# A change to a kernel

A Trainium2 kernel in raw Bass. Each change is traced through the code before it is run; then its result is given, and at the end why.

## The inputs

From the reference program:

~~~python
D_MODEL = 2048
BATCH = 1
SEQ = 256
DEPTH = 1
GRID_W = 64
CTX_LEN = 256
EPS = 1e-6
RWKV_HEADS = 16
RWKV_HEAD = 64
RWKV_DIM = RWKV_HEADS * RWKV_HEAD
DECAY_LORA = 96
AAA_LORA = 96
GATE_LORA = 256
N_DIR = 2
DECAY_SCALE = math.exp(-0.5)
LNX_EPS = 64e-5
MLA_HEADS = 16
Q_LORA = 512
KV_LORA = 512
QK_NOPE = 128
QK_ROPE = 64
V_HEAD = 128
ROPE_THETA = 10000.0
ATTN_SCALE = (QK_NOPE + QK_ROPE) ** -0.5
Q_BLOCK = 128
D_FF = 5632
CONV_W = 3
N_BRANCH = 2
RWKV_IN = 3 * RWKV_DIM + N_DIR * DECAY_LORA + N_DIR * AAA_LORA + GATE_LORA
MLA_IN = Q_LORA + KV_LORA + QK_ROPE
GATE_IN = N_BRANCH * D_MODEL
D_IN = RWKV_IN + MLA_IN + GATE_IN
RWKV_SPLITS = [RWKV_DIM, 2 * RWKV_DIM, 3 * RWKV_DIM,
               3 * RWKV_DIM + N_DIR * DECAY_LORA,
               3 * RWKV_DIM + N_DIR * (DECAY_LORA + AAA_LORA)]
DEPTH_2 = 2
D_POOL = D_MODEL // 2
D_ATTN = D_MODEL // 2
D_MIX = D_POOL + D_ATTN
POOL_WINDOWS = (2, 4, 8, 16)
N_POOL_GROUPS = len(POOL_WINDOWS)
O_POOL_V = 0
def setup_inputs(seed=0):
    out = dict(first_inputs(seed))
    for name, value in second_inputs(seed + 1).items():
        if name != "x":
            out[name + "_2"] = value
    return out
def setup_inputs(seed=0):
    import zlib
    import numpy as np
    out = dict(_drawn_inputs(seed))
    spreads = {}
    factors = {'norm_mix_pre': 4.66,
     'norm_mix_post': 8.0,
     'norm_ffn_pre': 6.715,
     'norm_ffn_post': 8.0,
     'rwkv_k_k': 46.211,
     'rwkv_k_a': 6.018,
     'rwkv_lnx_w': 38.494,
     'rwkv_lnx_b': 37.079,
     'mla_q_norm': 8.0,
     'mla_kv_norm': 8.0,
     'gate_b': 8.0,
     'ffn_conv_b': 8.0,
     'norm_w_2': 4.159,
     'pool_scale_2': 6.495,
     'q_norm_w_2': 8.0,
     'k_norm_w_2': 8.0,
     'lambda_q1_2': 3.711,
     'lambda_k1_2': 23.709,
     'lambda_k2_2': 7.969,
     'subln_w_2': 42.324}
    for name, (base, spread) in spreads.items():
        noise = np.random.default_rng([zlib.crc32(name.encode()), seed]).standard_normal(out[name].shape)
        drawn = base * np.exp(spread * noise) if base else spread * noise
        out[name] = __import__('jax').numpy.asarray(drawn.astype(out[name].dtype))
    for name, factor in factors.items():
        out[name] = (out[name] * factor).astype(out[name].dtype)
    return out
~~~

## The kernel

This version passes the check below. Parts that the changes do not touch are left out, as marked.

~~~python
from contextlib import ExitStack
import numpy as np
import concourse.bass as bass
from concourse import mybir
F32 = mybir.dt.float32
F32R = mybir.dt.float32r
ACT = mybir.ActivationFunctionType
ALU = mybir.AluOpType
AX = mybir.AxisListType
P = 128
D = 2048
DC = D // P
TOK = 256
T2 = 2 * TOK
N = 512
# ... lines 16 to 30 left out
LA = 3
ADA_RAW = 3
ADA_HEAD = 8
HALF = D // 2
PHASES = [("ckv", 1, 16, 4, 3), ("kpe", 1, 16, 1, 0), ("cq", 1, 16, 4, 3), ("mla", 8, 8, 7, 7),
          ("kv", 4, 16, 4, 3), ("r", 2, 16, 4, 3), ("lora", 1, 16, 4, 3), ("gl", 1, 16, 2, 1),
          ("rwkv", 8, 0, 0, 0), ("gate", 8, 16, 4, 3), ("rproj", 4, 8, 4, 3), ("mproj", 4, 16, 4, 3),
          ("wout", 4, 16, 4, 3), ("ffn0", 1, 32, 8, 6), ("ffn", 10, 48, 8, 18), ("ffn1", 1, 16, 0, 12)]
# ... lines 39 to 46 left out
        c, b, d = c + n * nc_, b + n * nb, d + n * nd
    return chunk, block, done
C0, B0, D1 = _bases()
# ... lines 50 to 56 stand in the diff
       ("conv_w0", 44), ("conv_w1", 44), ("conv_w2", 44), ("conv_b", 44), ("q_norm", 4), ("kv_norm", 4),
       ("mu", 30), ("b_ada_2", 96), ("norm_2", 32), ("pool_scale", 16), ("qn_2", 2), ("kn_2", 2),
       ("subln", 2), ("lambda", 8)]
# ... lines 60 to 64 left out
CONST = [("ident", 128), ("ones", 128), ("bones", 128), ("bmean", 128), ("sel", 8), ("eps", 2), ("one", 1),
# ... lines 66 to 98 left out
    put("eps", np.tile(np.array([[EPS, LNX_EPS]], np.float32), (P, 1)))
# ... lines 100 to 129 left out
def head_constants():
    c = np.zeros((P, HCOLS), np.float32)
    half, row = np.arange(P) // 64, np.arange(P) % 32
# ... lines 133 to 138 left out
def at(labels, label, it=0, base=0):
    return base + it * len(labels) + labels.index(label) + 1
# ... lines 141 to 147 left out
def build(nc, A, out):
    ctx = ExitStack()
    with ctx:
# ... lines 151 to 153 left out
        def sb(name, shape, kb, dt=F32):
            return nc.alloc_sbuf_tensor_at(name, shape, dt, offset=SBUF0 + int(kb * 1024))
        psum = ctx.enter_context(nc.psum_tensor("psum", [P, 8, 512], F32))
        PS = [psum[:, i, :] for i in range(8)]
# ... lines 158 to 175 left out
        D0 = 70
# ... lines 177 to 188 left out
        oT = sb("oT", [P, 16, TOK], D0 + 90)
# ... lines 190 to 209 left out
        cond_l = sb("cond_l", [P, 2, D], D0 + 121.75)
        junk_l = sb("junk_l", [P, 2, HALF], D0 + 113.75)
# ... lines 212 to 242 left out
        fin = sb("fin", [P, 2, TOK], D0 + 114)
# ... lines 244 to 246 left out
        yacc = sb("yacc", [P, TOK], D0 + 120)
# ... lines 248 to 255 left out
        y_all = sb("y_all", [P, 9, TOK], D0 + 128)
        g_rwkv = sb("g_rwkv", [P, DC, TOK], D0 + 0)
        g_mla = sb("g_mla", [P, DC, TOK], D0 + 32)
        yhi = sb("yhi", [P, 8, TOK], D0 + 64, F32R)
        ylo = sb("ylo", [P, 8, TOK], D0 + 72, F32R)
        ohi = sb("ohi", [P, DC, TOK], D0 + 16, F32R)
        olo = sb("olo", [P, DC, TOK], D0 + 48, F32R)
        mrg = sb("mrg", [P, DC, TOK], D0 + 105.75)
        mhi = sb("mhi", [P, DC, TOK], D0 + 0, F32R)
        mlo = sb("mlo", [P, DC, TOK], D0 + 32, F32R)
# ... lines 266 to 284 left out
        nsq6 = sb("nsq6", [P, 2, T2], D0 + 84)
        nrs6 = sb("nrs6", [P, T2], D0 + 80)
        mix = sb("mix", [P, DC, T2], D0 + 64)
# ... lines 288 to 293 stand in the diff
        sq2 = sb("sq2", [P, 4, T2], D0 + 120)
        rope2 = sb("rope2", [P, 2, TOK], D0 + 128)
        rs2 = sb("rs2", [P, T2], D0 + 130)
# ... lines 297 to 305 left out
        def C(name, a=0, b=None):
            w = dict(CONST)[name]
            return con[:, COFF[name] + a:COFF[name] + (w if b is None else b)]
        def H(name, rows=slice(0, P)):
# ... lines 310 to 314 left out
        ident, ones, bones, bmean, rot = C("ident"), C("ones"), C("bones"), C("bmean"), C("rot")
# ... lines 316 to 336 left out
        cond_in2 = sem("cond_in2")
# ... lines 338 to 366 left out
        rw_pe = sem("rw_pe")
        rw_act = sem("rw_act")
        rw_dve = sem("rw_dve")
        def scan_steps(*more):
            return [f"Z{d}{i}" for i in range(1, 7) for d in range(2)] + list(more)
        FIRST_PE = ["kn", "w0", "w1", "a0", "a1", "kx", "al0"]
        FIRST_ACT = ["sq", "kn", "nx", "w0", "w1", "a0", "a1", "E0", "E1", "dc"]
        FIRST_DVE = ["rc", "L0", "L1", "kd", "kk", "bt", "abk0", "abk1", "rs", "I0"]
        RW_PE = ["be0", "trv", "al1", "B01", "ta0", "B11", "X01", "Y01", "tb0", "X11", "Y11", "be1"]
# ... lines 376 to 380 left out
        RW_ACT = ["v", "ta0", "X01", "Y01", "tb0", "X11", "Y11", "sq", "X02", "Y02", "tk0", "X12", "Y12", "sd", "kn"]
        RW_ACT += ["ta1", "X03", "Y03", "w0", "X13", "Y13", "tb1", "w1", "a0", "nx", "X04", "Y04", "tk1", "X14", "Y14", "a1", "E0", "P10"]
        RW_ACT += ["P11", "Y05", "Y15", "gs", "E1", "WU0", "WU1", "yc", "dc"]
        RW_DVE = ["I1", "B01", "B11", "ar0", "B02", "B12", "ce", "ar1", "B03", "B13", "rc", "out", "L0", "B04", "B14", "L1", "kd"]
        RW_DVE += ["B05", "B15", "kk", "bv", "bt", "abk0", "W0", "W1", "abk1", "GH0", "Q", "GH1"] + scan_steps("I0", "rs")
        LAST_PE, LAST_ACT, LAST_DVE = ["mn", "vr"], ["sd"], ["ce", "out"]
        RW_END = len(FIRST_DVE) + 8 * len(RW_DVE) + len(LAST_DVE)
        SCAN = [[0, 1, 2, 3, 4, 5, 6, 7], [3, 2, 1, 0, 7, 6, 5, 4]]
        s_hi = sem("s_hi")
        s_lo = sem("s_lo")
        mg_done = sem("mg_done")
# ... lines 392 to 403 left out
        x2_in = sem("x2_in")
# ... lines 405 to 410 left out
        sg_done = sem("sg_done")
        at_pe = [sem(f"at_pe{l}") for l in range(2)]
        at_act = [sem(f"at_act{l}") for l in range(2)]
        at_dve = [sem(f"at_dve{l}") for l in range(2)]
# ... lines 415 to 425 left out
        AT_PE, AT_ACT, AT_DVE = [[], []], [[], []], [[], []]
# ... lines 427 to 463 left out
        def _(sp):
            def seg(view, c0, lc0, nch):
                for r in range(nch // 2):
                    lc = lc0 + 2 * r
                    src = view(r)
                    c = c0 + lc
                    if not isinstance(c, int) or c >= 2 * RAW:
                        sp.wait_ge(w_lo, c - 2 * RAW + 2)
                    slot = (lc // 2) % RAW
                    sp.dma_start(raw[:, slot, :, 0:src.shape[2]], src).then_inc(raw_in[slot], 16)
# ... lines 474 to 548 left out
        def _(pool):
            for i in range(4):
                pool.dma_start(xT[:, 4 * i:4 * i + 4, :], A["xT"][:, 4 * i:4 * i + 4, :]).then_inc(xT_in[i], 16)
            def reduce_in(n0, n1):
                for m in range(n0 // 2, n1 // 2):
                    if m >= 2:
                        pool.wait_ge(red_done, 2 * m - 2)
                    pool.dma_start(red_raw[m % 2][:, :], A["w_adaT"][m // 2 * P:m // 2 * P + P, m % 2 * HALF:m % 2 * HALF + HALF]).then_inc(red_in[m % 2], 16)
# ... lines 557 to 564 left out
            pool.dma_start(o_keep, oT[:, :, :]).then_inc(o_saved, 16)
# ... lines 566 to 593 left out
            pool.wait_ge(red_done, RED_EARLY)
# ... lines 595 to 612 left out
            def pair(it, snap, last):
# ... lines 614 to 617 left out
                pool.wait_ge(rw_dve, it * len(RW_DVE) + len(FIRST_DVE))
# ... lines 619 to 633 left out
                pool.wait_ge(rw_dve, at(RW_DVE, "bv", it, len(FIRST_DVE)))
# ... lines 635 to 644 left out
            pool.wait_ge(rw_dve, len(FIRST_DVE) + 8 * len(RW_DVE))
# ... lines 646 to 649 left out
            pool.wait_ge(rw_dve, RW_END)
            pool.dma_start(oT[:, :, :], o_keep).then_inc(o_in, 16)
            pool.wait_ge(ada_used, 8 * (ADA_HEAD + 24))
            reduce_in(RED_EARLY, RED_EARLY + 4)
# ... lines 654 to 665 stand in the diff
            pool.dma_start(hcon[:, :], A["hconsts"]).then_inc(hcon_in, 16)
            pool.wait_ge(hcon_in, 16)
            pool.wait_ge(crow_in, 16)
            for l in range(2):
# ... lines 670 to 678 left out
                pool.wait_ge(at_dve[l], 2 * len(AT_DVE[l]))
                pool.dma_start(xall[:, :, :], x2_keep).then_inc(x2_in, 16)
                pool.wait_ge(x2_in, 16 * l + 16)
        @block.tensor
        def _(pe):
# ... lines 684 to 702 left out
            def seg(c0, lc0, nch, b0, nblk, product, each=True, ready=None, between=None, parts=None):
                for k in range(nch):
                    slot = (lc0 + k) % HL
                    pe.wait_ge(w_lo, c0 + lc0 + k + 1)
                    if ready is not None:
                        pe.wait_ge(n_lo, ready + k + 1)
                    if parts and k % parts[1] == 0:
                        pe.wait_ge(s_lo, parts[0] + k // parts[1] + 1)
                    for m in range(nblk):
                        if k == 0 and callable(each):
                            each(m)
                        elif k == 0 and each:
                            pe.wait_ge(blk_free, b0 + m - 3)
                        pairs, dst, first = product(m, k, slot)
                        for i, (l, r) in enumerate(pairs):
                            mm = pe.matmul(dst, l, r, start=(k == 0 and i == 0 and first), stop=(k == nch - 1 and i == 2),
                                           skip_group_check=True)
                        if k == nch - 1 and m < nblk - 1:
                            mm.then_inc(blk_done, 1)
                    mm.then_inc(w_used, 1)
                    if between:
                        between(k)
            def rows(xhi, xlo, T, bank=0):
                def product(m, k, slot):
                    wh, wl = whi[:, slot, m * P:m * P + P], wlo[:, slot, m * P:m * P + P]
                    return [(wh, xhi(k)), (wh, xlo(k)), (wl, xhi(k))], PS[bank + m][:, 0:T], True
                return product
            h2 = rows(lambda k: hhi[:, :, k, :], lambda k: hlo[:, :, k, :], T2)
            h1 = rows(lambda k: hhi[:, 1, k, :], lambda k: hlo[:, 1, k, :], TOK)
            def total(n, j, of, src, bank=5, squares=None):
# ... lines 733 to 736 left out
                pe.matmul(PS[bank][:, 0:src.shape[-1]], ones, src, start=(j == 0), stop=(j == of - 1)).then_inc(n_mm, 1)
# ... lines 738 to 898 left out
            for it in range(8):
# ... lines 900 to 1095 left out
                for i in range(4, 8):
                    for d in range(2):
                        c = SCAN[d][i] - 4
# ... lines 1099 to 1110 stand in the diff
                for it in range(4):
                    seg(C0[name] + it * n, 0, n, B0[name] + it * 4, 4, x_, parts=(split, 4))
            def out_steps(g):
                for m in range(4):
                    total(WO, 4 * g + m, DC, nsqw[:, g % 2, m, :], 5, g + 1)
            for it in range(4):
                seg(C0["wout"] + it * 16, 0, 16, B0["wout"] + it * 4, 4, rows(lambda k: mhi[:, k, :], lambda k: mlo[:, k, :], TOK), parts=(6, 4),
                    between=lambda k: k == 12 and it > 0 and out_steps(it - 1))
# ... lines 1119 to 1121 left out
            f1 = rows(lambda k: fhi[:, k, :], lambda k: flo[:, k, :], TOK)
            f1_up = rows(lambda k: fhi[:, k, :], lambda k: flo[:, k, :], TOK, 4)
            ud = [rows(lambda k: uhi[:, k, :], lambda k: ulo[:, k, :], TOK, b) for b in (4, 0)]
# ... lines 1125 to 1132 left out
            for it in range(10):
                c, b = C0["ffn"] + it * 48, B0["ffn"] + it * 8
                seg(c, 0, 16, b, 4, f1, False, between=lambda k: k == 3 and pe.wait_ge(blk_free, b))
                down(c, 16, it, b)
                seg(c, 32, 16, b + 4, 4, f1_up, lambda m: pe.wait_ge(dn_free, it * 16 + 8 + m + 1),
                    between=lambda k: k == 3 and pe.wait_ge(dn_free, it * 16 + 16))
# ... lines 1139 to 1150 left out
            for l in range(2):
# ... lines 1152 to 1155 left out
                T = T2 if l == 0 else TOK
                t0 = T2 - T
# ... lines 1158 to 1181 left out
                def heads(it):
                    c, b0 = C0[f"qkv{'ab'[it]}{l}"], B0[f"qkv{'ab'[it]}{l}"]
                    def norms(k):
                        if k == 4:
# ... lines 1186 to 1188 left out
                            else:
                                pe.wait_ge(at_dve[l], len(AT_DVE[l]))
                        for b in {4: (0, 1, 2), 8: (3, 4, 5), 12: (6, 7)}.get(k, ()):
                            pe.wait_ge(blk_free, b0 + b + 1)
                            if b >= 3:
                                pe.wait_ge(at_dve[l], at(AT_DVE[l], f"t{b - 3}", it))
# ... lines 1195 to 1204 left out
                def attention(it, k):
                    def spread(i):
# ... lines 1207 to 1209 left out
                        if i >= 4:
                            pe.wait_ge(at_dve[l], at(AT_DVE[l], f"f{QK_HEADS[i - 4]}", it))
                        done(pe.matmul(PS[4 + i % 4][:, ts], H("spread_k" if b >= 4 else "spread_q", rows_), rs2[rows_, ts], start=True, stop=True,
                                       tile_position=(32 * (b % 4), 0)))
                    def scores(u):
                        h, t = units[u]
                        if u == 0:
                            pe.wait_ge(at_dve[l], at(AT_DVE[l], "f7", it))
# ... lines 1218 to 1224 left out
                    def turn(u):
                        pe.wait_ge(at_dve[l], at(AT_DVE[l], f"a{u}", it))
# ... lines 1227 to 1238 left out
                    if k in HEADS_AT[l]:
                        j = 4 * HEADS_AT[l].index(k)
                        pe.wait_ge(at_dve[l], at(AT_DVE[l], "rc", it))
# ... lines 1242 to 1249 left out
                    if k == SUMS_AT[l]:
                        pe.wait_ge(at_act[l], at(AT_ACT[l], "o3", it))
                        for h in range(4):
                            mm = pe.matmul(PS[4][32 * h:32 * h + 32, t0:T2], H("sum_o"), qk[:, h, t0:T2], start=True, stop=True, tile_position=(0, 32 * h))
                        done(mm)
                    if k == SPREAD_AT[l]:
                        pe.wait_ge(at_dve[l], at(AT_DVE[l], "rco", it))
                        for h in range(4):
                            rows_ = slice(32 * h, 32 * h + 32)
                            done(pe.matmul(PS[4 + h][:, t0:T2], H("spread_o", rows_), rs2[rows_, t0:T2], start=True, stop=True, tile_position=(32 * h, 0)))
                def gates(name, it):
                    for j in range(2):
                        seg(C0[f"{name}{l}"] + j * 16, 0, 16, B0[f"{name}{l}"] + j * 4, 4, hl, between=lambda k: attention(it, 16 * j + k))
                seg(C0[f"poolv{l}"], 0, 16, B0[f"poolv{l}"], 4, hl, ready=(2 + l) * DC + 8)
                seg(C0[f"poolv{l}"] + 16, 0, 16, B0[f"poolv{l}"] + 4, 4, hl, between=lambda k: pooled(0, k))
                heads(0)
                gates("poolg", 0)
# ... lines 1267 to 1273 stand in the diff
        def _(act):
            own = Own(act, act_own)
            def hi(c0, lcs, width=N):
                for lc in lcs:
                    c = c0 + lc
                    if lc % 2 == 0:
                        act.wait_ge(raw_in[(lc // 2) % RAW], 2 * c0 + 16 * (lc // 8 + 1))
                    if not isinstance(c, int) or c >= HL:
                        act.wait_ge(w_used, c - HL + 1)
                    act.activation(whi[:, lc % HL, 0:width], raw[:, (lc // 2) % RAW, lc % 2, 0:width], ACT.Copy).then_inc(w_hi, 1)
            def ada_take(g):
                act.wait_ge(ada_used, g * 8 + 8)
                act.activation(ada_sb[:, :], PS[4][:, 0:256], ACT.Copy).then_inc(ada_out, 1)
# ... lines 1287 to 1292 left out
            def square(n, j, src, dst):
                if j >= 2:
                    act.wait_ge(n_mm, M0[n] + j - 1)
                act.activation(dst, src, ACT.Square).then_inc(n_sq, 1)
            def root(n, dst, bank, width, steps=None):
                act.wait_ge(n_mm, M0[n + 1] if steps is None else M0[n] + steps)
                act.activation(dst, PS[bank][:, 0:dst.shape[-1]], ACT.Sqrt, bias=C("eps", 0, 1), scale=1.0 / width).then_inc(n_std, 1)
            def split(n, T, buf, dst):
                for k in range(n):
                    act.wait_ge(n_f32, nf[0] + 1)
                    act.activation(dst(k), like(buf[:, 1 + na[0] % 2, 0:T], dst(k)), ACT.Copy).then_inc(n_hi, 1)
                    na[0] += 1
                    nf[0] += 1
            def shifted_split(T, buf, shift, dst, after, width=N, then=None):
                for k in range(DC):
# ... lines 1308 to 1320 left out
                    act.activation(dst(k), like(f, dst(k)), ACT.Copy).then_inc(n_hi, 1)
# ... lines 1322 to 1346 left out
            for m in range(4):
                block_done(c + 16, D1["ckv"], m, 4)
                act.activation(ckv[:, m, :], PS[m][:, :], ACT.Copy).then_inc(blk_free, 1)
# ... lines 1350 to 1353 left out
            act.activation(kpe[:, :], PS[4][:, :], ACT.Copy).then_inc(blk_free, 1)
# ... lines 1355 to 1492 left out
            def first_done(ins, label):
                assert FIRST_ACT[first_n[0]] == label, label
                first_n[0] += 1
                ins.then_inc(rw_act, 1)
            fp = lambda n: act.wait_ge(rw_pe, at(FIRST_PE, n))
            fd = lambda n: act.wait_ge(rw_dve, at(FIRST_DVE, n))
# ... lines 1499 to 1506 left out
            for it in range(8):
                pe_at = lambda n: act.wait_ge(rw_pe, at(RW_PE, n, it, len(FIRST_PE)))
                dve_at = lambda n: act.wait_ge(rw_dve, at(RW_DVE, n, it, len(FIRST_DVE)))
# ... lines 1510 to 1512 left out
                def done(ins, label):
                    assert RW_ACT[step[0]] == label, (RW_ACT[step[0]], label)
                    step[0] += 1
                    ins.then_inc(rw_act, 1)
# ... lines 1517 to 1574 left out
                done(act.activation(gsb[:, :], PS[5][:, 0:TOK], ACT.Copy), "gs")
                decays(done, 1, dve_at)
                solved(0)
                solved(1)
                ada_take(it * 3 + ADA_HEAD + 2)
                pe_at("YZ")
# ... lines 1581 to 1620 stand in the diff
                    block_done(c + 16, D1["wout"] + it * 3, m, 4)
                    act.activation(wo[:, 4 * it + m, :], PS[m][:, 0:TOK], ACT.Copy).then_inc(blk_free, 1)
            out_squares(3)
# ... lines 1624 to 1629 left out
            def gate_out(c_end, d0):
                for m in range(4):
                    block_done(c_end, d0, m, 4)
                    act.activation(gpad[:, m, 1:TOK + 1], PS[m][:, 0:TOK], ACT.Copy).then_inc(blk_free, 1)
            def gelu(g, c):
                hi(c, range(16 + LA, 20 + LA))
                for m in range(4):
                    act.wait_ge(cv_done, g * 4 + m + 1)
                    act.activation(ge[:, m, :], ge[:, m, :], ACT.Gelu_apprx_tanh, bias=Vd("conv_b", g * 4 + m)).then_inc(ge_done, 1)
                    hi(c, range(20 + 2 * m + LA, 22 + 2 * m + LA))
            def u_split(b):
                for m in range(4):
                    act.wait_ge(blk_free, b + m + 1)
                    act.activation(uhi[:, m, :], ge[:, m, :], ACT.Copy).then_inc(u_hi, 1)
# ... lines 1644 to 1685 left out
            for l in range(2):
# ... lines 1687 to 1691 left out
                T = T2 if l == 0 else TOK
                t0 = T2 - T
# ... lines 1694 to 1696 left out
                for it in range(2):
                    c = C0[f"poolv{l}"] + it * 16
                    hi(c, range(LA if it else LA + 14, 16 + LA))
                    for m in range(4):
# ... lines 1701 to 1703 left out
                        if l == 0:
                            act.activation(xp[:, m, :, 16:16 + TOK], PS[m][:, :].rearrange("p (s t) -> p s t", t=TOK), ACT.Copy).then_inc(blk_free, 1)
                        else:
                            act.activation(xp[:, m, 1, 16:16 + TOK], PS[m][:, 0:TOK], ACT.Copy).then_inc(blk_free, 1)
                def done(ins):
                    ins.then_inc(at_act[l], 1)
                def heads(it):
# ... lines 1711 to 1718 left out
                    for i in range(3):
# ... lines 1720 to 1723 left out
                        else:
                            if l:
                                act.wait_ge(at_dve[l], at(AT_DVE[l], "z", it))
# ... lines 1727 to 1735 left out
                        for m in range(4):
                            block_done(c + 16 * i + 16, d0 + 3 * i, m, 4)
                            ts = slice(t0 if i == 0 else 0, T2)
                            dst = qk[:, 4 * i + m, ts] if i < 2 else v2[:, m, :]
                            act.activation(dst, PS[m][:, 0:dst.shape[1]], ACT.Copy).then_inc(blk_free, 1)
# ... lines 1741 to 1743 left out
                def attention(it, k):
# ... lines 1745 to 1750 left out
                    for u in units_at(l, k, 2):
                        nk = 2 if units[u][1] < 2 else 4
                        act.wait_ge(at_pe[l], at(AT_PE[l], f"T{u}", it))
                        done(act.activation(aTs[:, u % 2, 0:nk, :], PS[6][:, 0:nk * P].rearrange("p (k q) -> p k q", q=P), ACT.Copy))
                    for u in units_at(l, k, 0):
                        nk = TOK if units[u][1] < 2 else T2
                        act.wait_ge(at_dve[l], at(AT_DVE[l], f"mx{u}", it))
# ... lines 1758 to 1760 left out
                        act.activation(pr[:, i, 0, 0:nk], PS[4][:, 0:nk], ACT.Exp, bias=smx2[:, s + 2:s + 3], scale=DIFF_SCALE,
                                       accum_out=smx2[:, s + 4:s + 5])
                        done(act.activation(pr[:, i, 1, 0:nk], PS[5][:, 0:nk], ACT.Exp, bias=smx2[:, s + 3:s + 4], scale=DIFF_SCALE,
                                            accum_out=smx2[:, s + 5:s + 6]))
                    if k == SUMS_AT[l]:
                        act.wait_ge(at_pe[l], at(AT_PE[l], "no", it))
                        done(act.activation(rs2[:, t0:T2], PS[4][:, t0:T2], ACT.Sqrt, bias=C("eps", 0, 1), scale=1.0 / P))
                def gates(name, it):
                    for k in range(32):
# ... lines 1770 to 1775 stand in the diff
                            if n >= 4:
                                act.wait_ge(sg_done, n - 3)
                            act.activation(stmp[:, m, 0:T], PS[m][:, 0:T], ACT.Silu).then_inc(blk_free, 1)
                        attention(it, k)
                heads(0)
# ... lines 1781 to 1800 stand in the diff
        def _(dve):
            own = Own(dve, dve_own)
            def lo(c0, lcs, width=N):
                for lc in lcs:
                    dve.wait_ge(w_hi, c0 + lc + 1)
                    dve.tensor_tensor(wlo[:, lc % HL, 0:width], raw[:, (lc // 2) % RAW, lc % 2, 0:width],
                                      whi[:, lc % HL, 0:width].bitcast(F32), ALU.subtract).then_inc(w_lo, 1)
# ... lines 1808 to 1816 left out
            def ada_bias(g, mod, bias, n):
                dve.wait_ge(ada_fin, g + 1)
                dve.tensor_tensor(mod[:, bass.ds(n, 4), :], PS[4][:, 256:264].rearrange("p (m j) -> p m j", j=2),
                                  Vd(bias, n, 4).unsqueeze(2).to_broadcast([P, 4, 2]), ALU.add).then_inc(mod_ready, 1)
# ... lines 1821 to 1829 left out
            def rest(T, buf, dst, upto_):
                while rest.n < upto_:
# ... lines 1832 to 1834 left out
                    dve.tensor_tensor(d[0], like(buf[:, d[2], 0:T], d[0]), d[1].bitcast(F32), ALU.subtract).then_inc(n_lo, 1)
                    rest.n += 1
            rest.n, rest.dst = 0, {}
            def modulated(T, src, buf, rs, hi_of, lo_of, after, width=N, first=None):
                for k in range(DC):
# ... lines 1840 to 1846 left out
                    dve.tensor_tensor(buf[:, i % 2, 0:T], src(k), rs[:, 0:T], ALU.mult).then_inc(n_tt, 1)
# ... lines 1848 to 1853 left out
            def gained(n, T, src, buf, rs, g, hi_of, lo_of):
                for k in range(n):
# ... lines 1856 to 1860 left out
                    dve.scalar_tensor_tensor(buf[:, 1 + i % 2, 0:T], src(k), g(k), rs[:, 0:T], ALU.mult, ALU.mult).then_inc(n_f32, 1)
# ... lines 1862 to 1953 left out
            def shift(m, mu, n, dst, latents=False):
                s = slice(1, 2) if latents else slice(0, 2)
                dve.wait_ge(blk_free, n[0])
                src = pad[:, m, s, :]
# ... lines 1958 to 1962 left out
            def lo_reduced(c, cond, junk, n, skip=0, width=N, after=N):
                for i in range(skip, 16):
                    lo(c, (LA + i,), after if LA + i >= 16 else width)
                    for _ in range((i - skip + 1) * n // (16 - skip) - (i - skip) * n // (16 - skip)):
                        reduced(lo_reduced.n, cond, junk)
                        lo_reduced.n += 1
# ... lines 1969 to 2101 left out
            for it in range(8):
                step = [0]
                pe_at = lambda n: dve.wait_ge(rw_pe, at(RW_PE, n, it, len(FIRST_PE)))
                act_at = lambda n: dve.wait_ge(rw_act, at(RW_ACT, n, it, len(FIRST_ACT)))
                def done(ins, label):
                    assert RW_DVE[step[0]] == label, (RW_DVE[step[0]], label)
                    step[0] += 1
                    ins.then_inc(rw_dve, 1)
                    dve.wait_ge(rw_dve, at(RW_DVE, label, it, len(FIRST_DVE)))
# ... lines 2111 to 2183 left out
                    else:
                        inverse_step(own.then if i < 6 else lambda ins: done(ins, "I0"), 0, i - 2)
                scaled_r(done)
# ... lines 2187 to 2218 stand in the diff
                    TT(mrg[:, n, :], PS[m][:, 0:TOK].unsqueeze(1), g_rwkv[:, n, :], ALU.mult).then_inc(blk_free, 1)
# ... lines 2220 to 2226 stand in the diff
                    TT(g_mla[:, n, :], PS[m][:, 0:TOK].unsqueeze(1), g_mla[:, n, :], ALU.mult).then_inc(blk_free, 1)
                    dve.wait_ge(blk_free, B0["mproj"] + it * 4 + m + 1)
                    t = TT(mrg[:, n, :], mrg[:, n, :], g_mla[:, n, :], ALU.add)
# ... lines 2230 to 2239 stand in the diff
                rs = nrs3
                norm_scale(n, nrs3[:, :])
                if ready:
                    ready()
                for k in range(DC):
                    if k % 4 == 0:
                        own.then(TT(src[:, k:k + 4, :], src[:, k:k + 4, :], rs[:, 0:TOK].unsqueeze(1).to_broadcast([P, 4, TOK]), ALU.mult))
                    STT(dst(k), src[:, k, :], cf[:, k:k + 1], x1[:, k, :], ALU.mult, ALU.add).then_inc(x1_done, 1)
# ... lines 2248 to 2264 left out
            def gated(c_end, d0, g):
# ... lines 2266 to 2269 left out
                for m in range(4):
                    dve.wait_ge(u_hi, g * 4 + m + 1)
                    TT(ulo[:, m, :], ge[:, m, :], uhi[:, m, :].bitcast(F32), ALU.subtract).then_inc(u_lo, 1)
# ... lines 2273 to 2306 left out
            dve.wait_ge(red_done, RED_ALL)
            for l in range(2):
# ... lines 2309 to 2323 left out
                T = T2 if l == 0 else TOK
                t0 = T2 - T
# ... lines 2326 to 2348 left out
                def pooled(it, g):
                    dve.wait_ge(pw_mm, 4 * l + it * 2 + g + 1)
                    for j in range(2):
                        k = it * 4 + g * 2 + j
                        TS(mix[:, k, t0:T2], PS[5 + j][:, 0:T], V("pool_scale", 8 * l + k), None, ALU.mult).then_inc(pm_done, 1)
# ... lines 2354 to 2358 left out
                def done(ins, label, it):
                    ins.then_inc(at_dve[l], 1)
                    dve.wait_ge(at_dve[l], at(AT_DVE[l], label, it))
# ... lines 2362 to 2396 left out
                def attention(it, k):
# ... lines 2398 to 2422 left out
                    if k == SUMS_AT[l] + 1:
                        dve.wait_ge(at_act[l], at(AT_ACT[l], "rto", it))
                        done(dve.reciprocal(rs2[:, t0:T2], rs2[:, t0:T2]), "rco", it)
                    if k == SPREAD_AT[l]:
                        for h in range(4):
                            n = it * 4 + 8 + h
                            dve.wait_ge(at_pe[l], at(AT_PE[l], f"co{h}", it))
                            done(STT(mix[:, n, t0:T2], mix[:, n, t0:T2], sub2[:, l:l + 1], PS[4 + h][:, t0:T2], ALU.mult, ALU.mult), f"fo{h}", it)
                def gates(name, it):
                    def gated(j):
                        for m in range(4):
                            dve.wait_ge(blk_free, B0[f"{name}{l}"] + j * 4 + m + 1)
                            n = it * 8 + j * 4 + m
                            TT(mix[:, n, t0:T2], mix[:, n, t0:T2], stmp[:, m, 0:T], ALU.mult).then_inc(sg_done, 1)
                    for k in range(32):
                        lo(C0[f"{name}{l}"] + 16 * (k // 16), (LA + k % 16,))
# ... lines 2439 to 2444 stand in the diff
                    lo(C0[f"poolv{l}"] + 16, (LA + i,))
                    pool_steps(0, i)
                heads(0)
                dve.wait_ge(pm_done, 8 * l + 8)
                gates("poolg", 0)
# ... lines 2450 to 2465 stand in the diff
                        gate = lambda j: mod2[:, bass.ds(it * 4 + 48 * l + 32 + m, 1), j:j + 1].rearrange("p a b -> p (a b)")
                        if l == 0:
                            own.then(STT(xall[:, n, 0:TOK], PS[m][:, 0:TOK].unsqueeze(1), gate(1), xall[:, n, 0:TOK], ALU.mult, ALU.add))
                        STT(xall[:, n, TOK:T2], PS[m][:, T - TOK:T].unsqueeze(1), gate(0), xall[:, n, TOK:T2], ALU.mult, ALU.add).then_inc(blk_free, 1)
# ... lines 2470 to 2529 left out
~~~

## The check

Each version is built for the chip and then run in the instruction-level simulator with its race detector on. The run must end, and the outputs must be finite and agree with the reference within bounds. A version can fail by a data race, a semaphore race, a deadlock, NaN or inf, wrong values, a read of memory that it has not written, or a refusal by the build. The simulator fills memory that was never written with NaN and refuses most reads of bytes that still belong to an earlier tile.

## Change 1, to the kernel above

~~~diff
--- before.py
+++ after.py
@@ -50,7 +50,7 @@
 RED_FIRST = 8
 RED_KV0, RED_KV, RED_R, RED_GL, RED_GATE, RED_WOUT = 0, 16, 6, 8, 6, 8
 RED_EARLY = RED_KV0 + 3 * RED_KV + 2 * RED_R + RED_KV + RED_GL
-RED_MID = RED_EARLY + 8 * RED_GATE + 4 * RED_WOUT
+RED_MID = RED_EARLY + 7 * RED_GATE + 4 * RED_WOUT
 RED_ALL = 256
 RED_FFN = [10 if i < RED_ALL - RED_MID - 90 else 9 for i in range(10)]
 VEC = [("b_ada", 96), ("mix_pre", 16), ("mix_post", 16), ("ffn_pre", 16), ("ffn_post", 16), ("gate_b", 32),
@@ -288,6 +288,8 @@
         mixhi = sb("mixhi", [P, DC, T2], D0 + 0, F32R)
         mixlo = sb("mixlo", [P, DC, T2], D0 + 32, F32R)
         qk = sb("qk", [P, 8, T2], D0 + 96)
+        mixhi0 = sb("mixhi0", [P, 2, T2], D0 + 96, F32R)
+        mixlo0 = sb("mixlo0", [P, 2, T2], D0 + 100, F32R)
         v2 = sb("v2", [P, 4, N], D0 + 112)
         pr = sb("pr", [P, 3, 2, T2], D0 + 120)
         aTs = sb("aTs", [P, 2, 4, P], D0 + 132)
@@ -654,12 +656,12 @@
             pool.wait_ge(s_lo, 2)
             pool.dma_start(cond_l[:, :, :], cond_keep).then_inc(cond_in2, 16)
             pool.wait_ge(o_in, 16)
-            reduce_in(RED_EARLY + 4, RED_EARLY + 8 * RED_GATE + 4)
+            reduce_in(RED_EARLY + 4, RED_EARLY + 7 * RED_GATE + 4)
             pool.wait_ge(cond_in2, 16)
             pool.wait_ge(s_lo, 2 + 4)
             pool.dma_start(x1[:, :, :], A["xT"][:, :, TOK:T2]).then_inc(x1_in, 16)
             pool.wait_ge(x1_in, 16)
-            reduce_in(RED_EARLY + 8 * RED_GATE + 4, RED_ALL)
+            reduce_in(RED_EARLY + 7 * RED_GATE + 4, RED_ALL)
             pool.wait_ge(u_lo, 44)
             pool.wait_ge(red_done, RED_ALL)
             pool.dma_start(xall[:, :, 0:TOK], A["ctx_2T"]).then_inc(crow_in, 16)
@@ -1099,12 +1101,21 @@
                         for h in range(2):
                             mm = pe.matmul(PS[2 + c % 2][HS[h], ch(c // 2)], state(d, i)[HS[h], :], qt[d][HS[h], ch(c)], start=False, stop=(i == 7 and d == 1), skip_group_check=True)
                 done(mm, "YZ")
-            pe.wait_ge(rw_act, 8 * len(RW_ACT) + len(FIRST_ACT))
-            pe.matmul(PS[7][:, 0:TOK], bmean, yacc[:, :], start=True, stop=True).then_inc(rw_pe, 1)
-            pe.wait_ge(rw_dve, at(LAST_DVE, "ce", 0, 8 * len(RW_DVE) + len(FIRST_DVE)))
-            pe.matmul(PS[7][:, 0:TOK], bmean, fin[:, 1, :], start=True, stop=True).then_inc(rw_pe, 1)
-            pe.wait_ge(rw_dve, RW_END)
-            for it in range(8):
+            RW_ACT_END, RW_DVE_END = 8 * len(RW_ACT) + len(FIRST_ACT), 8 * len(RW_DVE) + len(FIRST_DVE)
+            def gate_free(m):
+                if m == 0:
+                    pe.wait_ge(rw_dve, RW_DVE_END)
+                if m == 2:
+                    pe.wait_ge(rw_act, RW_ACT_END)
+            def last_norm(k):
+                if k == 0:
+                    pe.wait_ge(rw_act, RW_ACT_END)
+                    pe.matmul(PS[7][:, 0:TOK], bmean, yacc[:, :], start=True, stop=True).then_inc(rw_pe, 1)
+                if k == 2:
+                    pe.wait_ge(rw_dve, at(LAST_DVE, "ce", 0, RW_DVE_END))
+                    pe.matmul(PS[7][:, 0:TOK], bmean, fin[:, 1, :], start=True, stop=True).then_inc(rw_pe, 1)
+            seg(C0["gate"], 0, 16, B0["gate"], 4, h1, each=gate_free, between=last_norm)
+            for it in range(1, 8):
                 seg(C0["gate"] + it * 16, 0, 16, B0["gate"] + it * 4, 4, h1)
             for name, n, xh, xl, split in (("rproj", 8, yhi, ylo, 0), ("mproj", 16, ohi, olo, 2)):
                 x_ = rows(lambda k: xh[:, k, :], lambda k: xl[:, k, :], TOK)
@@ -1267,7 +1278,7 @@
                 heads(1)
                 gates("attng", 1)
                 pe.wait_ge(at_dve[l], 2 * len(AT_DVE[l]))
-                xm = rows(lambda k: mixhi[:, k, t0:T2], lambda k: mixlo[:, k, t0:T2], T)
+                xm = rows(lambda k: (mixhi0 if k < 2 else mixhi)[:, k, t0:T2], lambda k: (mixlo0 if k < 2 else mixlo)[:, k, t0:T2], T)
                 for it in range(4):
                     seg(C0[f"out{l}"] + it * 16, 0, 16, B0[f"out{l}"] + it * 4, 4, xm, parts=(10 + 8 * l, 2))
         @block.scalar
@@ -1581,40 +1592,52 @@
                 done(act.activation(yacc[:, :].rearrange("p (b e c) -> p b e c", e=2, c=CH), psum[:, 2:4, 0:P].rearrange("p e (b c) -> p b e c", c=CH), ACT.Copy), "yc")
                 dve_at("Z16")
                 chunk_decays(done)
-            act.wait_ge(rw_pe, at(LAST_PE, "vr", 0, 8 * len(RW_PE) + len(FIRST_PE)))
-            act.activation(yacc[:, :], PS[7][:, 0:TOK], ACT.Sqrt, bias=C("eps", 1, 2)).then_inc(rw_act, 1)
-            def split_hi(src, dst, ready=None, n=4):
-                for g in range(src.shape[1] // n):
-                    if ready:
-                        ready(g)
-                    act.activation(dst[:, n * g:n * g + n, :], src[:, n * g:n * g + n, :], ACT.Copy).then_inc(s_hi, 1)
-            act.wait_ge(rw_dve, RW_END)
-            split_hi(y_all[:, 1:9, :], yhi)
+            def split_hi(src, dst, g, n=4):
+                act.activation(dst[:, n * g:n * g + n, :], src[:, n * g:n * g + n, :], ACT.Copy).then_inc(s_hi, 1)
             for half, dst in enumerate((g_rwkv, g_mla)):
                 for it in range(4):
                     c, d0 = C0["gate"] + half * 64 + it * 16, D1["gate"] + half * 12 + it * 3
-                    hi(c, range(LA, 16 + LA))
+                    if half == 0 and it == 0:
+                        hi(c, (3, 4, 5))
+                        act.wait_ge(rw_pe, at(LAST_PE, "vr", 0, 8 * len(RW_PE) + len(FIRST_PE)))
+                        act.activation(yacc[:, :], PS[7][:, 0:TOK], ACT.Sqrt, bias=C("eps", 1, 2)).then_inc(rw_act, 1)
+                        hi(c, range(6, 10))
+                        act.wait_ge(rw_dve, RW_END)
+                        for g in range(2):
+                            split_hi(y_all[:, 1:9, :], yhi, g)
+                        hi(c, range(10, 16 + LA))
+                    else:
+                        hi(c, range(LA, 16 + LA))
                     for m in range(4):
                         block_done(c + 16, d0, m, 4)
                         act.activation(dst[:, bass.ds(it * 4 + m, 1), :], PS[m][:, 0:TOK].unsqueeze(1), ACT.Sigmoid,
                                        bias=Vd("gate_b", it * 4 + 16 * half + m)).then_inc(blk_free, 1)
             act.wait_ge(w_used, C0["rproj"])
             act.wait_ge(o_in, 16)
-            split_hi(oT, ohi)
-            for name, n in (("rproj", 8), ("mproj", 16)):
-                for it in range(4):
-                    hi(C0[name] + it * n, range(LA, n + LA))
-            split_hi(mrg, mhi, lambda g: act.wait_ge(mg_done, g + 1 if g < 3 else 4))
+            for it in range(4):
+                hi(C0["rproj"] + it * 8, range(LA, 8 + LA))
+                split_hi(oT, ohi, it)
+            for it in range(4):
+                hi(C0["mproj"] + it * 16, range(LA, 8))
+                if it:
+                    act.wait_ge(mg_done, it)
+                    split_hi(mrg, mhi, it - 1)
+                hi(C0["mproj"] + it * 16, range(8, 16 + LA))
             def out_squares(g):
                 act.wait_ge(blk_free, B0["wout"] + 4 * g + 4)
                 if g >= 2:
                     act.wait_ge(n_mm, M0[WO] + 4 * g - 4)
                 act.activation(nsqw[:, g % 2, :, :], wo[:, 4 * g:4 * g + 4, :], ACT.Square).then_inc(n_sq, 1)
-            act.wait_ge(s_lo, 2 + 4 + 4)
             for it in range(4):
                 c = C0["wout"] + it * 16
-                hi(c, range(LA, 8))
-                if it:
+                if it == 0:
+                    hi(c, range(LA, 6))
+                    act.wait_ge(mg_done, 4)
+                    split_hi(mrg, mhi, 3)
+                    hi(c, range(6, 8))
+                    act.wait_ge(s_lo, 2 + 4 + 4)
+                else:
+                    hi(c, range(LA, 8))
                     out_squares(it - 1)
                 hi(c, range(8, 16 + LA))
                 for m in range(4):
@@ -1770,6 +1793,9 @@
                         j = k // 16
                         c = C0[f"{name}{l}"] + 16 * j
                         hi(c, (LA + k % 16,))
+                        if it == 1 and k == 31:
+                            act.wait_ge(at_dve[l], 2 * len(AT_DVE[l]))
+                            act.activation(mixhi0[:, :, t0:T2], mix[:, 0:2, t0:T2], ACT.Copy).then_inc(s_hi, 1)
                         for m in range(4 if k % 16 == 15 else 0):
                             n = 16 * l + 8 * it + 4 * j + m
                             block_done(c + 16, D1[f"{name}{l}"] + 3 * j, m, 4)
@@ -1781,20 +1807,24 @@
                 gates("poolg", 0)
                 heads(1)
                 gates("attng", 1)
-                act.wait_ge(at_dve[l], 2 * len(AT_DVE[l]))
                 act.wait_ge(w_used, C0[f"out{l}"])
-                split_hi(mix[:, :, t0:T2], mixhi[:, :, t0:T2], lambda g: act.wait_ge(sg_done, 16 * l + 16), 2)
+                for i in range(16):
+                    if i % 2 == 0 and i < 14:
+                        if i == 10:
+                            act.wait_ge(sg_done, 16 * l + 16)
+                        split_hi(mix[:, :, t0:T2], mixhi[:, :, t0:T2], i // 2 + 1, 2)
+                    hi(C0[f"out{l}"], (LA + i,))
                 if l == 0:
                     act.wait_ge(s_lo, 18)
-                    for it in range(4):
+                    for it in range(1, 4):
                         for i in range(16):
                             hi(C0["out0"] + it * 16, (LA + i,))
-                            if it and i in (3, 6, 9, 12):
+                            if i in (3, 6, 9, 12):
                                 out_square(4 * it - 5 + i // 3)
                     for q in range(12, 16):
                         out_square(q)
                 else:
-                    for it in range(3):
+                    for it in range(1, 3):
                         hi(C0["out1"] + it * 16, range(LA, 16 + LA))
             hi(C0["out1"] + 48, range(LA, 16))
         @block.vector
@@ -2187,32 +2217,33 @@
                 ada(2)
             last_done = lambda ins, label: (ins.then_inc(rw_dve, 1), dve.wait_ge(rw_dve, at(LAST_DVE, label, 0, 8 * len(RW_DVE) + len(FIRST_DVE))))
             centred(last_done, lambda n: dve.wait_ge(rw_pe, at(LAST_PE, n, 0, 8 * len(RW_PE) + len(FIRST_PE))))
+            lo(C0["gate"], (3, 4, 5))
             dve.wait_ge(rw_in2, 8 * 32 + 16)
             normed(last_done, lambda n: dve.wait_ge(rw_act, at(LAST_ACT, n, 0, 8 * len(RW_ACT) + len(FIRST_ACT))), 8)
             TT, TS, STT = dve.tensor_tensor, dve.tensor_scalar, dve.scalar_tensor_tensor
             ns = [0]
-            def split_lo(src, hi_, lo_, n=4):
-                for g in range(src.shape[1] // n):
-                    s = slice(n * g, n * g + n)
-                    ns[0] += 1
-                    dve.wait_ge(s_hi, ns[0])
-                    TT(lo_[:, s, :], src[:, s, :], hi_[:, s, :].bitcast(F32), ALU.subtract).then_inc(s_lo, 1)
+            def split_lo(src, hi_, lo_, g, n=4):
+                s = slice(n * g, n * g + n)
+                ns[0] += 1
+                dve.wait_ge(s_hi, ns[0])
+                TT(lo_[:, s, :], src[:, s, :], hi_[:, s, :].bitcast(F32), ALU.subtract).then_inc(s_lo, 1)
             def block_done(c_end, d0, m, nblk):
                 if m < nblk - 1:
                     dve.wait_ge(blk_done, d0 + m + 1)
                 else:
                     dve.wait_ge(w_used, c_end)
-            split_lo(y_all[:, 1:9, :], yhi, ylo)
-            for it in range(8):
-                if it == 0:
-                    lo(C0["gate"], range(LA, LA + RED_FIRST))
-                    dve.wait_ge(cond_in2, 16)
-                lo_reduced(C0["gate"] + it * 16, cond_l, junk_l, RED_GATE, RED_FIRST if it == 0 else 0)
-            split_lo(oT, ohi, olo)
+            lo(C0["gate"], range(6, 10))
+            for g in range(2):
+                split_lo(y_all[:, 1:9, :], yhi, ylo, g)
+            lo(C0["gate"], range(10, 16 + LA))
+            dve.wait_ge(cond_in2, 16)
+            for it in range(1, 8):
+                lo_reduced(C0["gate"] + it * 16, cond_l, junk_l, RED_GATE)
             dve.wait_ge(blk_free, B0["rproj"])
             for it in range(4):
                 c = C0["rproj"] + it * 8
                 lo(c, range(LA, 8 + LA))
+                split_lo(oT, ohi, olo, it)
                 for m in range(4):
                     block_done(c + 8, D1["rproj"] + it * 3, m, 4)
                     n = bass.ds(it * 4 + m, 1)
@@ -2220,7 +2251,10 @@
             dve.wait_ge(blk_free, B0["mproj"])
             for it in range(4):
                 c = C0["mproj"] + it * 16
-                lo(c, range(LA, 16 + LA))
+                lo(c, range(LA, 8))
+                if it:
+                    split_lo(mrg, mhi, mlo, it - 1)
+                lo(c, range(8, 16 + LA))
                 for m in range(4):
                     block_done(c + 16, D1["mproj"] + it * 3, m, 4)
                     n = bass.ds(it * 4 + m, 1)
@@ -2230,10 +2264,11 @@
                     if m < 3:
                         own.then(t)
                 t.then_inc(mg_done, 1)
-            split_lo(mrg, mhi, mlo)
+            lo(C0["wout"], (3, 4, 5))
+            split_lo(mrg, mhi, mlo, 3)
             dve.wait_ge(s_lo, ns[0])
             for it in range(4):
-                lo_reduced(C0["wout"] + it * 16, cond_l, junk_l, RED_WOUT)
+                lo_reduced(C0["wout"] + it * 16, cond_l, junk_l, RED_WOUT, 0 if it else 3)
             assert lo_reduced.n == RED_MID
             def residual(n, dst, src, g0, post, ready):
                 own.then(TT(cf[:, :], mod1[:, g0:g0 + 16, 0], V(post, 0, 16), ALU.mult))
@@ -2439,6 +2474,10 @@
                         attention(it, k)
                         if k == 17:
                             gated(0)
+                        if it == 1 and k == 31:
+                            ns[0] += 1
+                            dve.wait_ge(s_hi, ns[0])
+                            TT(mixlo0[:, :, t0:T2], mix[:, 0:2, t0:T2], mixhi0[:, :, t0:T2].bitcast(F32), ALU.subtract).then_inc(s_lo, 1)
                     gated(1)
                 lo(C0[f"poolv{l}"], range(LA + 14, 16 + LA))
                 for i in range(16):
@@ -2450,16 +2489,18 @@
                 heads(1)
                 gates("attng", 1)
                 dve.wait_ge(sg_done, 16 * l + 16)
-                split_lo(mix[:, :, t0:T2], mixhi[:, :, t0:T2], mixlo[:, :, t0:T2], 2)
-                dve.wait_ge(x2_in, 16 * l + 16)
                 def out_add(it, ahead):
                     c = C0[f"out{l}"] + it * 16
                     for i in range(13 + ahead):
+                        if it == 0 and i % 2 == 0 and i < 14:
+                            split_lo(mix[:, :, t0:T2], mixhi[:, :, t0:T2], mixlo[:, :, t0:T2], i // 2 + 1, 2)
                         lo(c, (LA + i,))
                         if l == 0 and it and i in (4, 7, 10, 13):
                             q = 4 * it - 5 + (i - 1) // 3
                             if q:
                                 add_square(X3, q, nsq6, nacc6[:, :])
+                    if it == 0:
+                        dve.wait_ge(x2_in, 16 * l + 16)
                     for m in range(4):
                         block_done(c + 16, D1[f"out{l}"] + it * 3, m, 4)
                         n = bass.ds(it * 4 + m, 1)
~~~

### Trace

1. Hunks in order.
   - `RED_MID`: 7 instead of 8 gate shares. The two pool `reduce_in` bounds move with it.
   - New `mixhi0` (D0+96..100) and `mixlo0` (D0+100..104) lie over `qk`.
   - PE: the last two `bmean` matmuls (PS[7], `rw_pe`) move into the first gate segment; `gate_free` replaces the `blk_free` wait; the wait for `RW_END` goes.
   - PE: `xm` takes chunks 0 and 1 from the new buffers.
   - ACT: `split_hi` handles one group per call. The y split goes inside gate block 0, the `oT` split into rproj, the `mrg` split into mproj and wout, the mix split into gates k=31 and the out loop.
   - DVE: `split_lo` and the `lo` calls are interleaved to match; `lo_reduced` starts at gate block 1; the wout skip is 3 on the first block; the `x2_in` wait moves.

2. Counts. `RED_EARLY` = 0+48+12+16+8 = 84. `RED_MID` = 84+42+32 = 158. The FFN list has 256-158-90 = 8 tens and 2 nines, 98 in all, and 158+98 = 256. The pool bounds are 88 and 130; the gates use up to 126. The assertion on `lo_reduced.n` holds, since the skip of 3 still spreads 8 reductions over 13 steps.

3. Could the first gate block deadlock? Chunks 0 to 2 are split ahead (LA = 3). PE runs chunk 0 and issues "mn", which needs only `RW_ACT_END`. DVE `centred` gives "ce", then does `lo` of 3, 4, 5. ACT does `hi` of 3, 4, 5 before waiting for "vr". Even with HL as small as 4, `hi(5)` needs chunk 1 used, which PE reaches without any new split. PE issues "vr" after chunk 2, ACT takes the root, DVE "out" follows and `RW_END` is met. `hi` of 6 to 9 then needs at most chunk 5, and chunks 3 to 5 were split by DVE before `normed`. No cycle.

4. Banks in that block. Banks 0 and 1 wait for all DVE loop steps, and banks 2 and 3 also for `RW_ACT_END`, which follows the "yc" read of `psum[:, 2:4, 0:P]`. Bank 7 is written again only after "ce". ACT's loop reads of banks 0 and 1 are partly in omitted lines, so that part stays unverified.

5. y split and `cond_l`. `y_all` is at D0+128..137, under `cond_l` (121.75..137.75). Pool waits `s_lo` 2 before loading, and that is met only after both y splits. DVE waits `cond_in2` before the first `lo_reduced`. Ordered.

6. `oT` split, now spread over rproj. Does anything overwrite `oT` while later groups remain unsplit? `oT` is [P,16,256] fp32, 16384 bytes, at D0+90, so it ends at D0+106. `mrg = sb("mrg", [P, DC, TOK], D0 + 105.75)` starts 256 bytes below that end. So `mrg[:, 0, 0:64]` and `oT[:, 15, 192:256]` are the same bytes.
   - Before: `split_lo(oT, ohi, olo)` finished all four groups on DVE ahead of the rproj loop that writes `mrg`. The overlap was harmless.
   - After, DVE trip it=0: `lo`, `split_lo(oT, ohi, olo, 0)` (chunks 0..3), then for m=0 `TT(mrg[:, n, :], PS[m]..., g_rwkv[:, n, :], ALU.mult)` with n=0. This replaces `oT[:, 15, 192:256]`.
   - Trips 1 and 2 split chunks 4..7 and 8..11.
   - Trip 3: ACT `split_hi(oT, ohi, 3)` and DVE `split_lo(oT, ohi, olo, 3)` read chunks 12..15, including the replaced 64 columns.

7. Could ACT have read group 3 before the overwrite? Its call follows `hi(C0["rproj"] + 24, range(3, 11))`, whose last chunk waits `w_used` >= C0+35-HL. With `lc % HL` slots of [P, 512] weights, twice (hi and lo, 2 KiB each), HL of 26 or more would take over 100 KiB below D0 = 70 KiB, so HL is smaller. PE must therefore have passed chunk 8, the start of it=1, where m=0 waits `blk_free` >= B0+4-3 = B0+1. That is the increment on the very `mrg[:, 0]` write. The overwrite always comes first, and the chain DVE `blk_free`, PE `w_used`, ACT orders the two, so this is no race. DVE's read in trip 3 is later on DVE behind the wait for that ACT split.

8. Is the first write ordered against the `oT` reload? ACT waits `o_in` 16 before group 0, and DVE waits the matching `s_hi` before its `mrg` write. The DMA has landed, so the corruption is not undone.

9. Size of the damage. `ohi`+`olo` for chunk 15, tokens 192..255, hold the gated rwkv projection instead of the attention output of the sixteenth head. mproj contracts this chunk into all 2048 output features of those 64 tokens. One of sixteen chunks is wrong by the order of its own size, far above rounding, and it continues into `mrg`, wout, the residual and the second layer. The values stay finite.

10. `mrg` split in mproj. `mhi` (D0+0..16) covers `g_rwkv`, dead after rproj. `mlo` (D0+32..48) covers `g_mla`; group it-1 overwrites chunks whose product was taken in trip it-1. `mg_done` it orders ACT, `s_hi` orders DVE. Clean. In wout, `hi(7)` needs at most chunk 3, which DVE `lo` of 3, 4, 5 supplies, and PE's `s_lo` 7 comes from mproj trip 1.

11. `mixhi0`. At it=1, k=31 ACT waits for all of `AT_DVE`. The final "fo" steps follow "co", which follows the PE reads of `qk`, so `qk` is dead. `mix[:, 0:2]` is finished because at k=15 ACT waited `sg_done` >= 16l+8. The DVE attention call at k=31 comes before its own `s_hi` wait, and "rto" sits at `SUMS_AT`, before `SPREAD_AT` on ACT, so no cycle shows. Whether `xall` stays clear of D0+96..104 is in omitted lines.

12. Out loop. Split g = 1..7 at even i. `mix` 8..11 are covered by the k=31 wait `sg_done` 16l+12, and 12..15 by the wait at i=10. PE's `s_lo` base is 10+8l: 2+4+4 = 10, then 8 per layer. Consistent.

13. Weighing. Banks 0 and 1 and `xall` rest on unseen lines and show no fault. The overlap of `mrg` and `oT` is on printed lines, is met on every schedule, and is ordered by semaphores, so the race detector should stay silent and the run should end. The forecast is finite outputs that disagree with the reference, from the last 64 tokens of `oT` chunk 15.

Verdict before the run: it gives wrong values (chance of passing: 4 in 100).

### Result

The version read memory that it had not written, or went out of bounds.

~~~text
RuntimeError: Attempt to read data for sbuf tensor oT_82 (id: 39) accessed memory that's potentially conflicting with
  - mrg_184 (line 155, 
~~~

## Trying a fix

Step 6 found it: the message, cut after `line 155`, names `oT_82` as read and `mrg_184` as conflicting. Group 3 must be split before `mrg` chunk 0 is written. Rotating the groups keeps the spread splits; `mproj` then needs all four, `s_lo` 6, before its first chunk.

~~~diff
--- before.py
+++ after.py
@@ -1120,4 +1120,5 @@
             for name, n, xh, xl, split in (("rproj", 8, yhi, ylo, 0), ("mproj", 16, ohi, olo, 2)):
                 x_ = rows(lambda k: xh[:, k, :], lambda k: xl[:, k, :], TOK)
+                pe.wait_ge(s_lo, split + n // 4)
                 for it in range(4):
                     seg(C0[name] + it * n, 0, n, B0[name] + it * 4, 4, x_, parts=(split, 4))
@@ -1617,5 +1618,5 @@
             for it in range(4):
                 hi(C0["rproj"] + it * 8, range(LA, 8 + LA))
-                split_hi(oT, ohi, it)
+                split_hi(oT, ohi, (it + 3) % 4)
             for it in range(4):
                 hi(C0["mproj"] + it * 16, range(LA, 8))
@@ -2244,5 +2245,5 @@
                 c = C0["rproj"] + it * 8
                 lo(c, range(LA, 8 + LA))
-                split_lo(oT, ohi, olo, it)
+                split_lo(oT, ohi, olo, (it + 3) % 4)
                 for m in range(4):
                     block_done(c + 8, D1["rproj"] + it * 3, m, 4)
~~~

Trip 0 now splits chunks 12..15 on both engines before the first `mrg` write, and later trips read only `oT` bytes outside `mrg`. PE waits for `s_lo` 2 and then 6; both counts are reached without any `mproj` matmul, so no cycle arises. The remaining risk is a fault hidden until now, most likely `mixhi0` or `mixlo0` against the unprinted place of `xall`, or the `mrg` splits inside mproj. A pass is the likelier result. Chance of passing: 80 in 100.

The patched version failed with a data race.

~~~text
RaceCondition: Single-core race (core 0)
WRITE(mrg_184) without proper synchronization with prior op READ(oT_82) which is DVE instruction #1683, but this WRITE is only synchronized with DVE instructions through #1679.
Prior Instruction I-44488 : DVE TensorTensor wait:S[s_hi]>=3 out=[dt.float32r@olo_183_set+3072:[[4096, 128], [1, 1024]]] in=[dt.float32@oT_82_set+3072:[[4096, 128], [1, 1024]], dt.float32@ohi_182_set+3072:[[4096, 128], [1, 1024]]] op=AluOpType.subtract  update:S[s_lo]++1
Current Instruction I-44490 : DVE TensorTensor wait:S[blk_done]>=109 out=[dt.float32@mrg_184_set:[[4096, 128], [1, 256]]] in=[dt.float32@psum_set:[[4096, 128], [1, 256]], dt.float32@g_rwkv_178_set:[[4096, 128], [1, 256]]] op=AluOpType.mult  update:S[blk_free]++1
~~~

### A second try, on top of the first

The first fault is gone, for the `oT` read now comes first; the patch fell short in the ordering. The message sets DVE's WRITE of `mrg_184`, I-44490, against its READ of `oT_82`, #1683, offset 3072, chunks 12..15; the write is synchronized only through #1679. In trip 0 `split_lo` for group 3 is followed by `block_done`, whose `blk_done` 109 comes from PE and rests on earlier `lo` work, not on that subtract. Its own increment of `s_lo`, to 3, is waited by nobody on DVE before the product writes `mrg` chunk 0. A repair can supply that wait on DVE, between the split and the `m` loop. `dve.wait_ge(s_lo, ns[0])` is the form already printed after the `mrg` split, ahead of the `junk_l` writes, and there the order is kept.

~~~diff
--- before.py
+++ after.py
@@ -2246,4 +2246,5 @@
                 lo(c, range(LA, 8 + LA))
                 split_lo(oT, ohi, olo, (it + 3) % 4)
+                dve.wait_ge(s_lo, ns[0])
                 for m in range(4):
                     block_done(c + 8, D1["rproj"] + it * 3, m, 4)
~~~

In trip 0 `ns[0]` is 3, so DVE waits until the read of chunks 12..15 has completed before it writes `mrg`. In trips 1 to 3 the counts are 4, 5 and 6, all given by DVE's own earlier subtracts, so no cycle can arise. The `mrg` splits in mproj are ordered through `mg_done` and `s_hi`. What remains is a later fault, likely around `mixhi0`, `mixlo0` and the unprinted place of `xall`. Chance of passing: 82 in 100.

The patched version passed the check.

The patch cures the fault and keeps the spread splits. The first try's "`mproj` then needs all four" is false: chunk 0 needs `s_lo` 4, chunks 4 and 8 need 5 and 6. PE's added wait is redundant: DVE now waits for 6 before the rproj `blk_free` that mproj's m = 0 awaits. For `mrg` itself the DVE wait is needed in trip 0 alone, since groups 0 to 2 of `oT` share no bytes with it. The run showed no fault at the suspected `mixhi0`; the other hunks were not run singly, nor was anything run on a chip.

## Why change 1 failed

The check's own text decides it: most reads of bytes that belong to another tile are refused. Before the change every `oT` group was read ahead of the first `mrg` write, and `lo(c, range(LA, 8 + LA))` followed the splits, so the `blk_done` wait also vouched for their completion. With the split of group 3 after that `lo`, as in the first try, DVE must wait for its own read. A chip would be harmed: by trip 3 those 64 columns hold the gated rwkv product (not run on a chip).

The trace in hindsight. Steps 6 to 8 reached the real cause, and their numbers hold on recount.

Step 13 went wrong. From "ordered by semaphores" it concluded that "the run should end" with finite wrong values. It assumed without checking that only the race detector and the final comparison could object. The statement of the check says that the simulator "refuses most reads of bytes that still belong to an earlier tile", so the refusal comes before the outputs are compared. Likely it falls on ACT's `split_hi(oT, ohi, 3)`, which precedes DVE's read.

Step 9's damage estimate fits what a chip would compute, but no run shows it. The race in the first try came from its new order, with group 3 split in trip 0, after `lo`, and is no miss of the trace. The patched version passed, and no second fault of the change showed.

To carry over. When a split of an old buffer is moved into the loop that writes a new one, add up both address ranges in bytes and check that the overlapped group is read, and that read complete, before the first write to the shared bytes. If it is not read first, this simulator refuses most such late reads, even ones that semaphores order, before any value is compared.
